# A change to a kernel

A Trainium2 kernel in raw Bass. Each change is traced through the code before it is run; then its result is given, and at the end why.

## The inputs

From the reference program:

~~~python
D_MODEL = 2048
BATCH = 1
SEQ = 512
DEPTH = 1
DEC_BATCH = 8
DEC_SEQ = 8
PAST_LEN = 512
PAGE_SIZE = 128
HEAD_DIM = 128
ATTN_HEADS = 8
DIL_GROUPS = ((128, 1), (512, 4), (2048, 16))
N_DIL = len(DIL_GROUPS)
ATTN_WIDTH = ATTN_HEADS * HEAD_DIM
QKV_WIDTH = N_DIL * ATTN_WIDTH
CHUNK = 128
GMLP_GROUPS = 8
GMLP_GROUP_DIM = 128
GMLP_WIDTH = GMLP_GROUPS * GMLP_GROUP_DIM
ROPE_THETA = 10000.0
LN_EPS = 1e-5
DN_ALPHA = float(2 * DEPTH) ** 0.25
DN_BETA = float(8 * DEPTH) ** -0.25
SPLIT_SIZES = (QKV_WIDTH, QKV_WIDTH, QKV_WIDTH, ATTN_WIDTH, GMLP_WIDTH, GMLP_WIDTH, GMLP_WIDTH, D_MODEL, D_MODEL)
SPLIT_POINTS = tuple(int(s) for s in np.cumsum(SPLIT_SIZES)[:-1])
IN_WIDTH = int(sum(SPLIT_SIZES))
kernel_name = "gated_dilated_attn_gmlp_deepnorm_step"
_drawn_inputs = setup_inputs
def setup_inputs(seed: int = 0) -> dict:
    key = jax.random.key(seed)
    ks = jax.random.split(key, 24)
    f32 = jnp.float32
    def nrm(k, shape, scale):
        return jax.random.normal(k, shape, f32) * scale
    inp = {}
    inp['x_prompt'] = nrm(ks[0], (BATCH, SEQ, D_MODEL), 1.0)
    inp['x_sample'] = nrm(ks[1], (DEC_BATCH, DEC_SEQ, D_MODEL), 1.0)
    for g, (win, _) in enumerate(DIL_GROUPS):
        keep = min(win, PAST_LEN)
        shp = (DEPTH, DEC_BATCH, keep, ATTN_HEADS, HEAD_DIM)
        inp['cache_k_w%d' % win] = nrm(ks[2 + 2 * g], shp, 1.0)
        inp['cache_v_w%d' % win] = nrm(ks[3 + 2 * g], shp, 1.0)
    inp['w_in'] = nrm(ks[8], (DEPTH, D_MODEL, IN_WIDTH), D_MODEL ** -0.5)
    inp['b_in'] = nrm(ks[9], (DEPTH, IN_WIDTH), 0.01)
    inp['w_s'] = nrm(ks[10], (DEPTH, GMLP_GROUPS, CHUNK, CHUNK), CHUNK ** -0.5)
    inp['b_s'] = 1.0 + nrm(ks[11], (DEPTH, GMLP_GROUPS, CHUNK), 0.1)
    inp['ln_v_g'] = 1.0 + nrm(ks[12], (DEPTH, GMLP_WIDTH), 0.05)
    inp['ln_v_b'] = nrm(ks[13], (DEPTH, GMLP_WIDTH), 0.02)
    inp['w_o_a'] = nrm(ks[14], (DEPTH, GMLP_WIDTH, D_MODEL), DN_BETA * GMLP_WIDTH ** -0.5)
    inp['w_o_b'] = nrm(ks[15], (DEPTH, ATTN_WIDTH, D_MODEL), DN_BETA * ATTN_WIDTH ** -0.5)
    inp['w_out'] = nrm(ks[16], (DEPTH, D_MODEL, D_MODEL), DN_BETA * D_MODEL ** -0.5)
    inp['ln_g'] = 1.0 + nrm(ks[17], (DEPTH, D_MODEL), 0.05)
    inp['ln_b'] = nrm(ks[18], (DEPTH, D_MODEL), 0.02)
    return inp
def setup_inputs(seed=0):
    import zlib
    import numpy as np
    out = dict(_drawn_inputs(seed))
    spreads = {}
    factors = {'cache_k_w128': 8.0,
     'cache_v_w128': 8.0,
     'cache_k_w512': 8.0,
     'cache_v_w512': 8.0,
     'cache_k_w2048': 8.0,
     'cache_v_w2048': 8.0,
     'b_in': 4.732,
     'b_s': 8.0,
     'ln_v_b': 2.754,
     'w_o_b': 3.869,
     'ln_b': 2.846}
    for name, (base, spread) in spreads.items():
        noise = np.random.default_rng([zlib.crc32(name.encode()), seed]).standard_normal(out[name].shape)
        drawn = base * np.exp(spread * noise) if base else spread * noise
        out[name] = __import__('jax').numpy.asarray(drawn.astype(out[name].dtype))
    for name, factor in factors.items():
        out[name] = (out[name] * factor).astype(out[name].dtype)
    return out
~~~

## The kernel

This version passes the check below. Parts that the changes do not touch are left out, as marked.

~~~python
from contextlib import ExitStack
import numpy as np
import concourse.bass as bass
from concourse import mybir
F32 = mybir.dt.float32
F32R = mybir.dt.float32r
ALU = mybir.AluOpType
ACT = mybir.ActivationFunctionType
P = 128
D = 2048
SEQ = 512
DEC_B = 8
DEC_T = 8
SAMP = DEC_B * DEC_T
TOK = SEQ + SAMP
HALF = TOK // 2
HEADS = 8
GROUPS = 3
# ... lines 19 to 30 left out
MASKED = -3.0e38
CACHED = 7 * P
NEW = GROUPS * SAMP
KEYS = 3 * P
# ... lines 35 to 51 left out
RING = 3
# ... lines 53 to 89 left out
def build(nc, x_t, x_res, near_k, ones_k, units_k, cache_v, w_in, bias_t, w_st, w8_t, b_s, ln_v_g, ln_v_b, w_o_a, w_o_b,
# ... lines 91 to 100 left out
    with ExitStack() as ctx:
        sem = lambda name: ctx.enter_context(nc.semaphore(name))
        top = 229344
        def sb(name, shape, at, dt=F32, end=top):
            assert at % 4 == 0 and at + 4 * int(np.prod(shape[1:])) <= end, (name, at)
            return nc.alloc_sbuf_tensor_at(name, list(shape), dt, offset=at)
        def row_of(at, end):
            place = [at]
            def put(name, *shape, dt=F32):
                size = -(-4 * int(np.prod(shape)) // 32) * 32
                place[0] += size
                return sb(name, (P,) + shape, place[0] - size, dt, end)
            return put
        base = 16512
        ident, bias, small = sb("ident", [P, P], base), sb("bias", [P, 136], base + 512), sb("small", [P, 32], base + 1056)
        QUAD = 4 * HK * HALF
        X1 = base + 1184
# ... lines 118 to 122 left out
        xh = [sb(f"xh{i}", [P, HK, HALF], X1 + i * QUAD, F32R) for i in range(7)]
        xl = [sb(f"xl{i}", [P, HK, HALF], X1 + (13 - i) * QUAD, F32R) for i in range(7)]
        xf = [sb(f"xf{i}", [P, HK, HALF], X1 + (13 - i) * QUAD) for i in range(7)]
        x_as = lambda i: xf[i][:]
        bufs = [sb(f"w_{n}", [P, HK, P], WT + i * 4096) for i, n in enumerate("abcde")]
        buf_a, buf_b, buf_c, buf_d, buf_e = bufs
        wph = [sb(f"wph{i}", [P, HK, P], WT + (5 + i) * 4096, F32R) for i in range(3)]
        wpl = [sb(f"wpl{i}", [P, HK, P], WT + (8 + i) * 4096, F32R) for i in range(3)]
        w_of = (buf_a, buf_c, buf_a, buf_e, buf_b, buf_c, buf_d)
        put = row_of(R, top)
        s1, s2, s3 = put("s1", HALF), put("s2", HALF), put("s3", HALF)
        stage0 = put("stage0", 2, TOK)
        xs = [sb(f"xs{i}", [P, HK, HALF], R + 3 * 1152 + 4608 + i * QUAD) for i in range(3)]
        stage = [stage0, put("stage1", 2, TOK)]
        rot = put("rot", 2, TOK)
        vsort = sb("vsort", [P, 4, P], R + 3 * 1152 + 2 * 4608)
# ... lines 139 to 141 left out
        xpre = sb("xpre", [P, HK, HALF], top - QUAD)
        raw = sb("raw", [P, RING, QB, P], WT)
        wh = sb("wh", [P, RING, QB, P], WT + RING * 2048, F32R)
        wl = sb("wl", [P, RING, QB, P], WT + 2 * RING * 2048, F32R)
        put = row_of(FREE, X2)
        HEAD_ROW = 2 * GROUPS * TOK + GROUPS * 5 * P + TOK
        qkv = put("qkv", 2, HEAD_ROW)
        qz = put("qz", TOK)
        far_1, far_2, otmp = put("far_1", 4, SAMP), put("far_2", SAMP), put("otmp", SAMP)
        psn, smask, sums = put("psn", GROUPS, SAMP), put("smask", KEYS + NEW), put("sums", P)
        GQ = GROUPS * TOK
        qT = [[qkv[:, p, g * TOK:(g + 1) * TOK] for g in range(GROUPS)] for p in range(2)]
        kT = [[qkv[:, p, GQ + g * TOK:GQ + (g + 1) * TOK] for g in range(GROUPS)] for p in range(2)]
        vN = [[qkv[:, p, 2 * GQ + g * 5 * P:2 * GQ + (g + 1) * 5 * P].rearrange("p (c d) -> p c d", c=5)
               for g in range(GROUPS)] for p in range(2)]
        zt = [qkv[:, p, HEAD_ROW - TOK:] for p in range(2)]
        put = row_of(R2, top)
        gstage = put("gstage", TOK)
        place_v = R2 + 2304
        cache = put("cache", 4, 7, P)
        vl = sb("vl", [P, 4, 7, P], place_v, F32R)
# ... lines 163 to 177 stand in the diff
        lnvg, lnvb = sb("lnvg", [P, WIDTH], FREE + 2 * QUAD), sb("lnvb", [P, WIDTH], FREE + 2 * QUAD + 4096)
        ybh, ybl = sb("ybh", [P, HEADS, TOK], X1, F32R), sb("ybl", [P, HEADS, TOK], X1 + 2 * QUAD, F32R)
        yah, yal = sb("yah", [P, HEADS, TOK], X2, F32R), sb("yal", [P, HEADS, TOK], X2 + 2 * QUAD, F32R)
        put = row_of(R2, R)
        ostage = put("ostage", 2, TOK)
        gbuf = put("gbuf", 4, TOK)
        mtmp = put("mtmp", TOK)
        xn = sb("xn", [P, 2, 5, P], X2 + 3 * QUAD)
        rstat, rmv, shift = put("rstat", 5, KB, 6), put("rmv", 5, 2), put("shift", 5)
        put = row_of(R, top)
        vn = put("vn", 5, WIDTH)
        wct, bsb, w8 = put("wct", HEADS, P), put("bsb", HEADS, P), put("w8", HEADS, SAMP)
        ym = put("ym", TOK)
        tri, tri8 = put("tri", P), put("tri8", SAMP)
        vstat, vmv = put("vstat", 5, 2, 6), put("vmv", 5, 2)
        mh, ml = sb("mh", [P, KB, TOK], X1, F32R), sb("ml", [P, KB, TOK], R, F32R)
        lng, lnb = sb("lng", [P, D], FREE), sb("lnb", [P, D], FREE + 8192)
        res = sb("res", [P, 5, D], FREE + 4 * QUAD)
        acc = ctx.enter_context(nc.psum_tensor("acc", [P, 2, 1024], F32))
        turn = ctx.enter_context(nc.psum_tensor("turn", [P, 2, 512], F32))
# ... lines 198 to 207 stand in the diff
        b_in = [sem(f"b_in_{n}") for n in "abcd"]
        b_sum, b_round, b_split, b_used = sem("b_sum"), sem("b_round"), sem("b_split"), sem("b_used")
        s_copied, c_added, acted = sem("s_copied"), sem("c_added"), sem("acted")
        roped, tg_done, v_sorted = sem("roped"), sem("tg_done"), sem("v_sorted")
        item_turned, item_read = sem("item_turned"), sem("item_read")
        s_stored, v_stored, q_stored = [sem("s_stored0"), sem("s_stored1")], [sem("v_stored0"), sem("v_stored1")], sem("q_stored")
        rest_zero, pre_in, pre_round, pre_split = sem("rest_zero"), sem("pre_in"), sem("pre_round"), sem("pre_split")
        w_loaded = [sem(f"w_loaded{i}") for i in range(RING)]
        w_round, w_split, w_used = sem("w_round"), sem("w_split"), sem("w_used")
        acc_read, g_stored = sem("acc_read"), sem("g_stored")
        head_in, consts = [sem("head_in0"), sem("head_in1")], sem("consts")
# ... lines 219 to 225 stand in the diff
        v_in = [sem(f"v_in{i}") for i in range(4)]
        v_round, v_split, ps_split, pv_used = sem("v_round"), sem("v_split"), sem("ps_split"), sem("pv_used")
        biased, expd, normed = sem("biased"), sem("expd"), sem("normed")
        y_done, y_stored, vector_done = sem("y_done"), sem("y_stored"), sem("vector_done")
        yb_in, yb_round, yb_split = sem("yb_in"), sem("yb_round"), sem("yb_split")
        gate_in, g_sig = [sem(f"gate_in{i}") for i in range(4)], sem("g_sig")
        merged, b_product = sem("merged"), sem("b_product")
        vn_in, lnv_in, tg_in, mix_in, mix_ready = sem("vn_in"), sem("lnv_in"), sem("tg_in"), sem("mix_in"), sem("mix_ready")
        v_var, v_sqrt, v_norm, gv_stored = sem("v_var"), sem("v_sqrt"), sem("v_norm"), sem("gv_stored")
        mixed_out, mixed_read = sem("mixed_out"), sem("mixed_read")
        y_mixed, y_ready, ya_round, ya_split = sem("y_mixed"), sem("y_ready"), sem("ya_round"), sem("ya_split")
        m_round, m_split = sem("m_round"), sem("m_split")
        out_read_acc, out_turned, out_read = sem("out_read_acc"), sem("out_turned"), sem("out_read")
        xn_in = [sem("xn_in0"), sem("xn_in1")]
        ln_in, o_var, o_sqrt = sem("ln_in"), sem("o_var"), sem("o_sqrt")
        o_norm_v, o_norm_p, o_stored = sem("o_norm_v"), sem("o_norm_p"), sem("o_stored")
        o_gained, o_centred = sem("o_gained"), sem("o_centred")
        o_scaled, o_stats = sem("o_scaled"), sem("o_stats")
        block = ctx.enter_context(nc.Block())
        ds = bass.ds
        def pair_cols(f, k):
# ... lines 247 to 358 left out
        def _(pool):
            pool.dma_start(ident[:], c_id).then_inc(tables_in, 16)
# ... lines 361 to 423 left out
            def load_queries(h):
                if h > 0:
                    pool.wait_ge(ones_sum, 8 * h)
# ... lines 427 to 429 left out
            def load_ones(h, b):
                if 8 * h + b >= 2:
                    pool.wait_ge(ones_sum, 8 * h + b - 1)
                pool.dma_start(ones[:, b % 2, :], ones_k[h, b]).then_inc(ones_in[b % 2], 16)
# ... lines 434 to 458 left out
            for dst, src in ((mask, c_mask), (smask, c_smask), (sums, c_sum)):
# ... lines 460 to 527 left out
            for n in range(6):
# ... lines 529 to 531 left out
                pool.tensor_tensor(t, t, lnb[0:tile_rows(c), cols], ALU.add).then_inc(o_norm_p, 1)
# ... lines 533 to 542 left out
        def _(pe):
            def product(p, j, r):
# ... lines 545 to 559 left out
                for k in range(HK):
                    if is_at(p, 0) and k in ((0, 4) if j == 0 else (0,)):
                        pe.wait_ge(x_split, j + 1 + (j > 0 or k == 4))
                    for t, (w, a) in enumerate(((wph, xh), (wph, xl), (wpl, xh))):
                        done = pe.matmul(bank, w[ring][:, k, :], a[x][:, k, :],
                                         start=(j in (0, 1, 3, 5) and k == 0 and t == 0),
                                         stop=(k == HK - 1 and t == 2), skip_group_check=True)
                done.then_inc(b_used, 1)
            def turn_item(b, parts):
                for c, src in enumerate(parts):
                    rows = src.shape[-1]
                    done = pe.transpose(turn[0:rows, b, c * P:(c + 1) * P], src, ident[:])
                done.then_inc(item_turned, 1)
# ... lines 573 to 601 left out
            def quarter(q, moving, ks, p, n, first, last):
# ... lines 603 to 605 left out
                for t, (w, low) in enumerate(((wh, False), (wh, True), (wl, False))):
                    for h in range(2):
                        done = pe.matmul(accv[p][:, h, :], w[:, q % RING, n, :], moving(k, h, low),
                                         start=(first and n == 0 and t == 0),
                                         stop=(last and n == QB - 1 and t == 2))
                if n == QB - 1:
                    done.then_inc(w_used, 1)
            def x_of(k, h, low):
                return (xl if low else xh)[((A11, A21), (A12, A22))[k // HK][h]][:, k % HK, :]
            def turn_blocks(f, name, pairs_):
                n = TURN_NAMES.index(name)
                if n % 2 == 0:
# ... lines 618 to 621 left out
                    if name == ("pt", 0, 0) and not is_at(f, 1):
                        pe.wait_ge(ps_split, 3 * (f - 1))
                for cols, src, rows, width in pairs_:
                    done = pe.transpose(turn[0:width, n % 2, cols:cols + rows], src, ident[0:rows, 0:rows])
                done.then_inc(turned, 1)
            def frame(f, par):
                def bank_free(name):
                    if not (is_at(f, 1) and name == "early"):
                        pe.wait_ge(score_read, score_no(f, name) - 1)
                def early_scores():
# ... lines 632 to 634 left out
                    for b in range(DEC_B):
                        pe.matmul(scp[0:SAMP, 0:P], qz[:, SAMP * b:SAMP * b + SAMP], near[:, b * P:(b + 1) * P],
                                  start=(b == 0), stop=(b == DEC_B - 1), skip_group_check=True)
                    for g in range(GROUPS):
                        done = pe.matmul(scp[0:SAMP, SEQ + g * SAMP:SEQ + (g + 1) * SAMP], qT[par][g][:, SEQ:TOK],
                                         kT[par][g][:, SEQ:TOK], start=True, stop=True)
                    done.then_inc(scored, 1)
                def far_scores():
                    bank_free("far")
                    pe.wait_ge(ones_sum, 8 * f)
                    pe.wait_ge(units_sum, 2 * f)
                    for j in range(4):
                        pe.matmul(scp[0:SAMP, SEQ + 32 * j:SEQ + 32 * j + 32], far_1[:, j, :], sums[:, 0:32],
                                  start=True, stop=True)
                    pe.matmul(scp[0:SAMP, SEQ + P:SEQ + 2 * P], far_2[:], sums[:], start=True, stop=True
                              ).then_inc(scored, 1)
                def prompt_scores(i):
                    bank_free(("qk", i))
                    cols = slice(i * P, (i + 1) * P)
                    pe.matmul(scp[:, 0:SEQ], qT[par][0][:, cols], kT[par][0][:, 0:SEQ], start=True, stop=True)
                    for g in (1, 2):
                        done = pe.matmul(scp[:, SEQ + (g - 1) * P:SEQ + g * P], qT[par][g][:, cols],
                                         kT[par][g][:, cols], start=True, stop=True)
                    done.then_inc(scored, 1)
                def prompt_out(i):
                    bank_free(("pv", i))
                    pe.wait_ge(turn_read, turn_no(f, ("pt", i, 1)))
                    for n in range(6):
                        g, tile = (0, n) if n < 4 else (n - 3, i)
                        done = pe.matmul(scp[:, 0:P], vN[par][g][:, tile, :], pt[:, n * P:(n + 1) * P],
                                         start=(n == 0), stop=(n == 5))
                    done.then_inc(scored, 1)
                def cached_out(b):
                    if b == 0:
                        bank_free("cached_pv")
# ... lines 670 to 680 stand in the diff
                    for g in range(GROUPS):
# ... lines 682 to 689 stand in the diff
                    nb = gate_block(f, u // 4)
                    if n == 0 and u % 4 == 0:
                        if is_at(f, 1) and u < 8:
                            pe.wait_ge(c_added, 4 * PAIRS_ALL)
                            pe.wait_ge(pre_split, 1)
                        else:
                            pe.wait_ge(acc_read, nb - 1)
                    quarter(QUARTERS * (f - 1) + u, x_of, range(QB * (u % 4), QB * (u % 4) + QB), (u // 4) % 2, n,
                            u % 4 == 0, u % 4 == 3)
                    for s in range(STEPS):
                        if part_of(f, s) != part:
                            continue
                        if s == SLOT_EARLY:
                            early_scores()
                        if s == SLOT_FAR:
                            far_scores()
                        for i in range(4):
                            if s == slot_turn_p(i):
                                pe.wait_ge(normed, 5 * (f - 1) + i + 1)
                                for half in range(2):
                                    turn_blocks(f, ("pt", i, half),
# ... lines 711 to 717 left out
                        if s == SLOT_PTS:
                            pe.wait_ge(normed, 5 * f)
                            turn_blocks(f, ("pts", 0), [(n_ * SAMP, ss[0:SAMP, n_ * P:(n_ + 1) * P], SAMP, P)
                                                        for n_ in range(3)])
                            turn_blocks(f, ("pts", 1), [(g * SAMP, ss[0:SAMP, KEYS + g * SAMP:KEYS + (g + 1) * SAMP],
# ... lines 723 to 729 left out
            def mix(g):
                if g == 0:
                    pe.wait_ge(v_norm, 5)
                    pe.wait_ge(mix_ready, 2)
                    pe.wait_ge(score_read, N_SC * HEADS)
                else:
                    pe.wait_ge(mixed_read, g)
                for c in range(4):
                    pe.matmul(scp[:, c * P:(c + 1) * P], vn[:, c, g * P:(g + 1) * P], wct[:, g, :],
                              start=True, stop=True)
                pe.matmul(scp[:, SEQ:SEQ + SAMP], vn[0:SAMP, 4, g * P:(g + 1) * P], w8[0:SAMP, g, :],
                          start=True, stop=True).then_inc(mixed_out, 1)
            def y_of(hi, lo):
                return lambda k, h, low: (lo if low else hi)[:, k, h * HALF:(h + 1) * HALF]
            def branch_block(q0, n, done, hi, lo, split):
                for v in range(2):
                    if v == 0 and q0 == Q_B and n < 2:
                        pe.wait_ge(acc_read, 2 * KB - 1 + n)
                    elif v == 0:
                        pe.wait_ge(merged, done + n - 1)
                    for i in range(QB):
                        if n == 0:
                            pe.wait_ge(split, QB * v + i + 1)
                        quarter(q0 + 2 * n + v, y_of(hi, lo), range(QB * v, QB * v + QB), n % 2, i,
# ... lines 754 to 762 left out
            def out_turn(n):
# ... lines 764 to 767 left out
                for c in range(4):
                    done = pe.transpose(turn[:, 0, c * P:(c + 1) * P], src[:, c * P:(c + 1) * P], ident[:])
                done.then_inc(out_turned, 1)
                pe.transpose(turn[0:SAMP, 1, 0:P], src[:, SEQ:TOK], ident[:]).then_inc(out_turned, 1)
# ... lines 772 to 783 left out
        def _(act):
            copy = lambda out, src: nc.scalar.activation(out, src, ACT.Copy)
            def round_product(p, j, r):
# ... lines 787 to 792 left out
                copy(wph[(r + j) % 3][:], w_of[j][:]).then_inc(b_round, 1)
            act.wait_ge(x_in[0], 16)
            copy(xh[A11][:, 0:4, :], xs[0][:, 0:4, :]).then_inc(x_round, 1)
            act.wait_ge(x_in[1], 16)
            copy(xh[A11][:, 4:8, :], xs[0][:, 4:8, :]).then_inc(x_round, 1)
            round_product(0, 0, 0)
            act.wait_ge(x_in[2], 16)
            copy(xh[A12][:], xs[1][:]).then_inc(x_round, 1)
            round_product(0, 1, 0)
            def round_operand(j):
                i = OPERAND[j]
                act.wait_ge(x_sum, {S2: 2, S1: 1, S3: 4, A22: 1, S4: 3}[i])
                copy(xh[i][:], x_as(i)).then_inc(x_round, 1)
            def evict(n, b, out, src):
                act.wait_ge(item_turned, n + 1)
                copy(out, src).then_inc(item_read, 1)
# ... lines 809 to 842 left out
            def pair(p, f, k, r, par, prev):
                b1, b2 = [bias[:, ds(c // P if isinstance(c, int) else pair_cols(0, k)[n] // P + f, 1)]
                          for n, c in enumerate(pair_cols(f, k))]
                last = is_at(f, 7) and k == HEAD_PAIRS - 1
                def put(out, j, sign, b, added):
                    act.wait_ge(b_used, PRODUCTS * p + j)
                    if not (isinstance(added, int) and added <= 0):
                        act.wait_ge(c_added, added)
                    nc.scalar.activation(out[:], bank_x, ACT.Identity, bias=b, scale=sign).then_inc(s_copied, 1)
# ... lines 852 to 869 left out
            copy(xh[A21][:], xpre[:]).then_inc(pre_round, 1)
            def rounded(q):
# ... lines 872 to 876 left out
                copy(wh[:, q % RING, :, :], raw[:, q % RING, :, :]).then_inc(w_round, 1)
# ... lines 878 to 880 left out
                rounded(q)
            after(1, PAIRS_ALL, ("uz", HEADS - 1, None), 0)
            after(2, PAIRS_ALL, ("uz", HEADS - 1, None), 0)
            def read_acc(q_end, p, n):
                act.wait_ge(w_used, q_end)
                if n > 0:
                    act.wait_ge(g_stored, 16 * n)
                else:
                    act.wait_ge(b_used, PRODUCTS * PAIRS_ALL)
                nc.scalar.activation(gstage[:].rearrange("p (h c) -> p h c", h=2), accv[p], ACT.Identity,
                                     bias=bias[:, ds(COL_GA // P + n, 1)]).then_inc(acc_read, 1)
            def frame(f, par):
                def turn_out(name):
                    n = TURN_NAMES.index(name)
                    bank = n % 2
                    act.wait_ge(turned, turn_no(f, name))
                    if name[0] == "pt":
                        i, half = name[1:]
                        if half == 0 and i > 0:
                            act.wait_ge(scored, signal_no(f, ("pv", i - 1)))
                        out, src = ((pt[:, 0:4 * P], turn[:, bank, :]) if half == 0
# ... lines 902 to 911 stand in the diff
                    copy(out, src).then_inc(turn_read, 1)
                def round_values(b):
                    slot = b % 4
                    act.wait_ge(v_in[slot], 16 * (2 * (f - 1) + b // 4 + 1))
                    if b == 0:
                        act.wait_ge(turned, turn_no(f, ("pt", 3, 1)))
                    elif b == 1:
                        act.wait_ge(scored, signal_no(f, ("pv", 3)))
                    else:
                        act.wait_ge(pv_used, 8 * (f - 1) + b - 1)
                    copy(vh[b % 2][:], cache[:, slot, :, :]).then_inc(v_round, 1)
                for part in range(PARTS):
                    u, n = divmod(part, QB)
                    q = QUARTERS * (f - 1) + u
                    if n == 0:
                        ahead(q)
                        if u % 4 == 0 and not (is_at(f, 1) and u == 0):
                            read_acc(q, (u // 4 - 1) % 2, gate_block(f, u // 4) - 1)
                    for s in range(STEPS):
                        if part_of(f, s) != part:
                            continue
                        for at, name in TURNS:
                            if at == s - 1:
# ... lines 935 to 940 left out
                        if s == SLOT_FAR + 1:
                            act.wait_ge(biased, 5 * f)
                            nc.scalar.activation(ss[0:SAMP], ss[0:SAMP], ACT.Exp, bias=small[0:SAMP, 4:5],
# ... lines 944 to 969 left out
            def round_ya(g):
                act.wait_ge(y_ready, g + 1)
                copy(yah[:, g, :], ym[:]).then_inc(ya_round, 1)
# ... lines 973 to 977 left out
            for t in range(32):
# ... lines 979 to 982 left out
                elif n > 0:
                    act.wait_ge(merged, 16 + n)
                    copy(mh[:, n - 1, :], m[:, n - 1, :]).then_inc(m_round, 1)
# ... lines 986 to 993 left out
            for n in range(16):
                for u in range(4):
# ... lines 996 to 998 left out
                    if n == 0 and u == 0:
                        act.wait_ge(merged, 32)
                        copy(mh[:, 15, :], m[:, 15, :]).then_inc(m_round, 1)
# ... lines 1002 to 1013 left out
        def _(dve):
# ... lines 1015 to 1026 left out
            def low(out, src, hi):
                return v.tensor_tensor(out, src, hi.bitcast(F32), ALU.subtract)
            def split_product(p, j, r):
                dve.wait_ge(b_round, PRODUCTS * p + j + 1)
                ring = (r + j) % 3
                low(wpl[ring][:], w_of[j][:], wph[ring][:]).then_inc(b_split, 1)
            def sum_1(p):
# ... lines 1034 to 1037 left out
                v.tensor_tensor(buf_e[:], buf_a[:], buf_b[:], ALU.add).then_inc(b_sum, 1)
            def sum_3(p):
                dve.wait_ge(b_in[3], 16 * (p + 1))
                dve.wait_ge(b_sum, 4 * p + 1)
                v.tensor_tensor(buf_b[:], buf_b[:], buf_d[:], ALU.add).then_inc(b_sum, 1)
            def sum_2(p):
                dve.wait_ge(b_split, PRODUCTS * p + 1)
                dve.wait_ge(b_sum, 4 * p + 2)
                v.tensor_tensor(buf_a[:], buf_a[:], buf_b[:], ALU.add).then_inc(b_sum, 1)
            def sum_4(p):
                dve.wait_ge(b_split, PRODUCTS * p + 2)
                dve.wait_ge(b_sum, 4 * p + 3)
                v.tensor_tensor(buf_c[:], buf_c[:], buf_a[:], ALU.add).then_inc(b_sum, 1)
            for piece in range(2):
                dve.wait_ge(x_round, piece + 1)
                ks = slice(4 * piece, 4 * piece + 4)
                low(xl[A11][:, ks, :], xs[0][:, ks, :], xh[A11][:, ks, :]).then_inc(x_split, 1)
            split_product(0, 0, 0)
            dve.wait_ge(x_round, 3)
            low(xl[A12][:], xs[1][:], xh[A12][:]).then_inc(x_split, 1)
# ... lines 1058 to 1067 left out
            v.tensor_tensor(x_as(S4), xs[1][:], x_as(S2), ALU.add).then_inc(x_sum, 1)
            v.tensor_tensor(x_as(S3), xs[0][:], xs[2][:], ALU.subtract).then_inc(x_sum, 1)
            dve.wait_ge(x_sum, 4)
            def split_operand(j):
                i = OPERAND[j]
                dve.wait_ge(x_round, j + 2)
                low(xl[i][:], x_as(i), xh[i][:]).then_inc(x_split, 1)
            def add(p, par, n, w, s, col, half, used, copied):
                dve.wait_ge(b_used, used)
                dve.wait_ge(s_copied, copied)
                v.tensor_tensor(stage[par][:, col, half * HALF:(half + 1) * HALF], w, s[:], ALU.add).then_inc(c_added, 1)
            def add_12(p, par):
                add(p, par, 4, bank_w, s2, 1, 0, PRODUCTS * p + 7, 4 * p + 2)
            def after(j, p, prev, par):
# ... lines 1082 to 1085 left out
                if kind == "qk":
                    done = 4 * (GROUPS * f + g)
                    if j == 1:
                        dve.wait_ge(c_added, 4 * p)
                        if not (is_at(f, 0) and g == 0):
                            dve.wait_ge(roped, done)
# ... lines 1092 to 1094 left out
                    if j == 3:
                        dve.wait_ge(roped, done + 2)
                        v.tensor_tensor(st[:], st[:], two(cos, whole), ALU.mult).then_inc(roped, 1)
                    if j == 4:
                        dve.wait_ge(roped, done + 3)
                        v.tensor_tensor(st[:], st[:], rot[:], ALU.add).then_inc(roped, 1)
# ... lines 1101 to 1124 left out
            def pair(p, f, k, r, par, prev):
                last = is_at(f, 7) and k == HEAD_PAIRS - 1
                for j in range(PRODUCTS):
                    if is_at(p, 0) and j < 5:
                        split_operand(j + 2)
                    if j == 5:
                        add(p, par, 2, bank_w, s3, 1, 1, PRODUCTS * p + 4, 4 * p + 3)
# ... lines 1132 to 1141 left out
                    if j == 2:
                        stage_free(f, k)
                        add(p, par, 1, bank_y, s1, 0, 0, PRODUCTS * p + 2, 4 * p + 1)
# ... lines 1145 to 1148 left out
                    if j == 6:
                        add(p, par, 3, bank_z, s1, 0, 1, PRODUCTS * p + 6, 4 * p + 4)
# ... lines 1151 to 1161 left out
            low(xl[A21][:], xpre[:], xh[A21][:]).then_inc(pre_split, 1)
            def split(q):
# ... lines 1164 to 1166 left out
                low(wl[:, q % RING, :, :], raw[:, q % RING, :, :], wh[:, q % RING, :, :]).then_inc(w_split, 1)
# ... lines 1168 to 1172 left out
            def frame(f, par):
                def spread_queries(par_, landed):
                    dve.wait_ge(head_in[par_], landed)
                    v.tensor_copy(qz[:].rearrange("p (b c) -> p b c", c=SAMP + DEC_T)[:, :, 0:DEC_T],
                                  qT[par_][0][:, SEQ:TOK].rearrange("p (b t) -> p b t", b=DEC_B)).then_inc(q_spread, 1)
                def far_ones(h, b):
# ... lines 1179 to 1183 left out
                    if 8 * h + b > 0:
                        dve.wait_ge(ones_sum, 8 * h + b)
                    keys = ones[:, b % 2, :].rearrange("p (j o x) -> p j o x", j=4, o=1).broadcast_to([P, 4, 2, P])
                    rows = qb[:, b, :, :].rearrange("p t d -> p (t d)").rearrange("p (o u x) -> p o u x", o=1, u=2)
                    links.then(v.tensor_tensor(prod[:], keys, rows.broadcast_to([P, 4, 2, P]), ALU.mult))
                    v.tensor_reduce(far_1[:, :, DEC_T * b:DEC_T * b + DEC_T],
                                    prod[:].rearrange("p j u (c d) -> p j (u c) d", d=32),
                                    mybir.AxisListType.X, ALU.add).then_inc(ones_sum, 1)
                def far_units(h, half):
# ... lines 1193 to 1196 left out
                    v.tensor_reduce(far_2[:, 32 * half:32 * half + 32], qu[:].rearrange("p b t d -> p (b t) d"),
                                    mybir.AxisListType.X, ALU.add).then_inc(units_sum, 1)
# ... lines 1199 to 1204 left out
                def masked(out, scores, add_, top_):
                    return v.tensor_tensor_reduce(out, scores, add_, SCALE, MASKED, ALU.add, ALU.max, top_)
                for part in range(PARTS):
                    u, n = divmod(part, QB)
                    if n == 0:
                        ahead(QUARTERS * (f - 1) + u)
                    if f == 1 and part == 1:
                        after(3, PAIRS_ALL, ("uz", HEADS - 1, None), 0)
                        v.memset(qz[:], 0.0).then_inc(zeroed, 1)
                    if f == 1 and part == 9:
                        dve.wait_ge(zeroed, 1)
                        spread_queries(0, 64)
                        for b in range(2):
                            far_ones(0, b)
                    for s in range(STEPS):
                        if part_of(f, s) != part:
                            continue
                        for b in range(DEC_B):
                            if s == SLOT_ONES[b] and not (b < 2 and f == HEADS):
                                far_ones(f - 1 + (b < 2), b)
                        for half in range(2):
                            if s == SLOT_UNITS[half]:
                                far_units(f - 1, half)
                        if s == SLOT_EARLY + 1:
                            if f == 1:
# ... lines 1230 to 1236 stand in the diff
                                   small[0:SAMP, 2:3]).then_inc(score_read, 1)
                        for i in range(4):
                            if s == slot_qk(i) + 1:
                                if i > 0:
                                    dve.wait_ge(turned, turn_no(f, ("pt", i - 1, 1)))
                                dve.wait_ge(scored, signal_no(f, ("qk", i)))
                                links.mark(masked(sc[:, 0:SEQ], scp[:, 0:SEQ], mask[:, (3 - i) * P:(7 - i) * P],
                                                  small[:, 16:17]))
                                masked(sc[:, SEQ:], scp[:, SEQ:SEQ + 2 * P], mask[:, 7 * P:],
                                       small[:, 17:18]).then_inc(score_read, 1)
                                links.wait()
                                dve.wait_ge(score_read, score_no(f, ("qk", i)))
                                links.then(v.tensor_tensor(small[:, 18:19], small[:, 16:17], small[:, 17:18], ALU.max))
                                negate(P, 19)
                            if s == slot_turn_p(i) - 1:
                                dve.wait_ge(expd, 5 * (f - 1) + i + 1)
                                normalise(sc[:], P, 20)
                            if s == slot_pv(i) + 1:
                                dve.wait_ge(scored, signal_no(f, ("pv", i)))
                                cols = slice(i * P, (i + 1) * P)
                                v.tensor_tensor(zt[par][:, cols], scp[:, 0:P], zt[par][:, cols], ALU.mult
                                                ).then_inc(score_read, 1)
                        if s == SLOT_FAR + 1:
                            dve.wait_ge(scored, signal_no(f, "far"))
                            masked(ss[0:SAMP, P:KEYS], scp[0:SAMP, SEQ:SEQ + 2 * P], smask[0:SAMP, P:KEYS],
                                   small[0:SAMP, 1:2]).then_inc(score_read, 1)
                            links.wait()
                            dve.wait_ge(score_read, score_no(f, "far"))
                            links.then(v.tensor_reduce(small[0:SAMP, 3:4], small[0:SAMP, 0:3],
                                                       mybir.AxisListType.X, ALU.max))
                            negate(SAMP, 4)
# ... lines 1268 to 1285 stand in the diff
                                low(vl[:, b % 4, :, :], cache[:, b % 4, :, :], vh[b % 2][:]).then_inc(v_split, 1)
                        if s == 37 and f < HEADS:
                            dve.wait_ge(scored, signal_no(f, "early"))
# ... lines 1289 to 1295 stand in the diff
                            dve.wait_ge(score_read, score_no(f, "sample_out"))
                            v.tensor_tensor(zt[par][:, SEQ:TOK], otmp[:], zt[par][:, SEQ:TOK], ALU.mult).then_inc(y_done, 1)
            frames(frame)
            def split_yb(h0, h1, src):
                dve.wait_ge(yb_round, h1)
                low(ybl[:, h0:h1, :], src, ybh[:, h0:h1, :]).then_inc(yb_split, h1 - h0)
            def statistics_v(c):
                rows = tile_rows(c)
                for h in range(2):
                    links.mark(v.bn_stats(vstat[0:rows, c, h, :], vn[0:rows, c, h * 512:(h + 1) * 512]))
            def normalise_v(c):
                rows = tile_rows(c)
                t = vn[0:rows, c, :]
                links.then(v.scalar_tensor_tensor(out=t, in0=t, scalar=vmv[0:rows, c, 0:1], in1=lnvg[0:rows, :],
                                                  op0=ALU.subtract, op1=ALU.mult))
                v.scalar_tensor_tensor(out=t, in0=t, scalar=vmv[0:rows, c, 1:2], in1=lnvb[0:rows, :],
                                       op0=ALU.mult, op1=ALU.add).then_inc(v_norm, 1)
            def mixed(g):
                dve.wait_ge(mixed_out, g + 1)
                if g > 0:
                    dve.wait_ge(ya_split, g)
                bs = bsb[:, g:g + 1, :]
                v.tensor_tensor(ym[:, 0:SEQ].rearrange("p (r c i) -> p r c i", r=4, c=4),
                                scp[:, 0:SEQ].rearrange("p (c r i) -> p r c i", c=4, r=4),
                                bs.rearrange("p o (i r) -> p r o i", r=4).broadcast_to([P, 4, 4, 32]),
                                ALU.add).then_inc(y_mixed, 1)
                v.tensor_tensor(ym[:, SEQ:TOK].rearrange("p (b t) -> p b t", b=DEC_B),
                                scp[:, SEQ:SEQ + SAMP].rearrange("p (b t) -> p b t", b=DEC_B),
                                bs[:, :, 0:DEC_T].broadcast_to([P, DEC_B, DEC_T]), ALU.add).then_inc(mixed_read, 1)
# ... lines 1325 to 1329 left out
            def split_ya(g):
                dve.wait_ge(ya_round, g + 1)
                low(yal[:, g, :], ym[:], yah[:, g, :]).then_inc(ya_split, 1)
            def merge(q0, n, count):
                dve.wait_ge(g_sig, count + n + 1)
                dve.wait_ge(w_used, q0 + 2 * n + 2)
                prod = accv[n % 2]
                g2 = gbuf[:, n % 4, :].rearrange("p (h c) -> p h c", h=2)
                if count == 0:
                    v.tensor_tensor(m[:, n, :].rearrange("p (h c) -> p h c", h=2), prod, g2,
                                    ALU.mult).then_inc(merged, 1)
                else:
                    v.tensor_tensor(mtmp[:].rearrange("p (h c) -> p h c", h=2), prod, g2,
                                    ALU.mult).then_inc(b_product, 1)
                    dve.wait_ge(b_product, n + 1)
                    v.tensor_tensor(m[:, n, :], m[:, n, :], mtmp[:], ALU.add).then_inc(merged, 1)
            def split_m(n):
                dve.wait_ge(m_round, n + 1)
                low(ml[:, n, :], m[:, n, :], mh[:, n, :]).then_inc(m_split, 1)
            for t in range(32):
# ... lines 1350 to 1362 left out
                if t == 7:
# ... lines 1364 to 1368 left out
                    v.tensor_scalar(vmv[:, :, 1], vmv[:, :, 1], LN_EPS, None, ALU.add).then_inc(v_var, 1)
# ... lines 1370 to 1393 left out
            def residual(n):
                dve.wait_ge(xn_in[n % 2], 16 * (n // 2 + 1))
                for part, (rows, c0, c1) in enumerate(((P, 0, 4), (SAMP, 4, 5))):
                    dve.wait_ge(out_turned, 2 * n + part + 1)
                    v.scalar_tensor_tensor(out=res[0:rows, c0:c1, n * P:(n + 1) * P], in0=xn[0:rows, n % 2, c0:c1, :],
                                           scalar=ALPHA, in1=turn[0:rows, part, 0:(c1 - c0) * P]
                                           .rearrange("p (c d) -> p c d", d=P),
                                           op0=ALU.mult, op1=ALU.add).then_inc(out_read, 1)
# ... lines 1402 to 1427 left out
            v.tensor_scalar(rmv[:, :, 1], rmv[:, :, 1], LN_EPS, None, ALU.add).then_inc(o_var, 1)
# ... lines 1429 to 1443 left out
            def scaled(n):
# ... lines 1445 to 1447 left out
                v.scalar_tensor_tensor(out=t, in0=t, scalar=rmv[:, c, 1:2], in1=lnb[:, cols],
                                       op0=ALU.mult, op1=ALU.add).then_inc(o_norm_v, 1)
# ... lines 1450 to 1452 left out
def tables():
    i, r = np.meshgrid(np.arange(P), np.arange(4), indexing="ij")
    prompt = (4 * i + r).T.reshape(-1)
    sample = PAST + np.tile(np.arange(DEC_T), DEC_B)
# ... lines 1457 to 1464 left out
    mask = np.where(np.concatenate(strip, 1), 0.0, MASKED).astype(np.float32)
    t = np.tile(np.arange(DEC_T), DEC_B)[:, None]
    b = np.repeat(np.arange(DEC_B), DEC_T)[:, None]
# ... lines 1468 to 1471 left out
    smask = np.zeros((P, KEYS + NEW), np.float32)
    smask[:SAMP] = np.where(np.concatenate(seen, 1), 0.0, MASKED)
    at = np.arange(P) % 32 * 4 + np.arange(P) // 32
    tri = (at[:, None] <= at[None, :]).astype(np.float32)
    tri8 = ((b == b.T) & (t <= t.T)).astype(np.float32)
    return (np.concatenate([cos, cos], 0), np.concatenate([sin, -sin], 0), mask, smask, tri, tri8,
            np.eye(P, dtype=np.float32), np.tile(np.eye(32, dtype=np.float32), (4, 4)))
def laid_out(x):
# ... lines 1480 to 1492 left out
    two = x["cache_k_w2048"][0].reshape(2, 4, 32, 2, DEC_T, HEADS, 4, 32)[:, :, :, 0]
# ... lines 1494 to 1497 left out
    at = np.arange(P) % 32 * 4 + np.arange(P) // 32
    w_s = x["w_s"][0]
    w_st = w_s[:, at][:, :, at].transpose(2, 0, 1)
# ... lines 1501 to 1507 left out
def kernel(**inputs):
# ... lines 1509 to 1517 left out
    c = [given("const_" + n, a) for n, a in zip(("cos", "sin", "mask", "smask", "tri", "tri8", "id", "sum"), tables())]
# ... lines 1519 to 1525 left out
    out = [y[:SEQ][back].reshape(1, SEQ, D), y[SEQ:SEQ + SAMP].reshape(DEC_B, DEC_T, D)]
    for g, keep in enumerate(_KEEPS):
        out += [t[:SEQ][back][SEQ - keep:, g].reshape(1, 1, keep, HEADS, P) for t in (k, v)]
    for g in range(GROUPS):
        out += [t[SEQ:SEQ + SAMP, g].reshape(1, DEC_B, DEC_T, HEADS, P) for t in (k, v)]
    out.append(got["out_gv"].reshape(1, DEC_B, DEC_T, WIDTH))
    return tuple(np.ascontiguousarray(a) for a in out)
~~~

## The check

Each version is built for the chip and then run in the instruction-level simulator with its race detector on. The run must end, and the outputs must be finite and agree with the reference within bounds. A version can fail by a data race, a semaphore race, a deadlock, NaN or inf, wrong values, a read of memory that it has not written, or a refusal by the build. The simulator fills memory that was never written with NaN and refuses most reads of bytes that still belong to an earlier tile.

## Change 1, to the kernel above

~~~diff
--- before.py
+++ after.py
@@ -163,15 +163,16 @@
         near = put("near", DEC_B * P)
         qb = put("qb", DEC_B, DEC_T, 32)
         qu, units = put("qu", 4, DEC_T, 32), put("units", 4, DEC_T, 32)
-        ones, prod = put("ones", 2, 4 * P), put("prod", 4, 2, P)
+        ones = put("ones", 2, 4 * P)
+        place_prod = place_v + (28 + 8 + 16 + 8 + 8 + 8) * P * 4
+        prod, osm = put("prod", 4, 2, P), sb("osm", [2 * DEC_T, 8 * P], place_prod)
         place_s = place_v + (28 + 56) * P * 4
         vh = [put("vh0", 7, P, dt=F32R), put("vh1", 7, P, dt=F32R)]
         sc = sb("sc", [P, 6 * P], place_s)
         pt = sb("pt", [P, 6 * P], place_s + CACHED * 4)
-        place_m = place_s + 2 * CACHED * 4
-        ss, psl = put("ss", KEYS + NEW), put("psl", 7 * SAMP + 4, dt=F32R)
-        osm = sb("osm", [DEC_T, 8 * P], place_m)
-        psh, mask = put("psh", 7 * SAMP + 4, dt=F32R), put("mask", 9 * P)
+        ss, ps = put("ss", KEYS + NEW), put("ps", 7 * 2 * SAMP + 16, dt=F32R)
+        mask = put("mask", 9 * P)
+        fold = sb("fold", [2 * DEC_T, DEC_T], base + 1184 - 32)
         m = sb("m", [P, KB, TOK], FREE)
         yb_raw = sb("yb_raw", [P, HEADS - 1, TOK], FREE)
         tg = sb("tg", [P, HEADS, TOK], FREE + 4 * QUAD)
@@ -198,10 +199,11 @@
         scp = ctx.enter_context(nc.psum_tensor("scp", [P, 1024], F32))
         accv = [acc[:, p, :].rearrange("p (h c) -> p h c", h=2)[:, :, 0:HALF] for p in range(2)]
         bank_x, bank_y, bank_w, bank_z = (accv[0][:, 0, :], accv[0][:, 1, :], accv[1][:, 0, :], accv[1][:, 1, :])
-        by_unit = lambda t: t[:, SAMP:SAMP + 136].rearrange("p (u w) -> p u w", w=68)[:, :, 0:SAMP].rearrange(
-            "p u (b x) -> p u b x", x=8)[:, :, :, 0:4]
-        by_class = lambda t: t[:, 3 * SAMP:3 * SAMP + 260].rearrange("p (c w) -> p c w", w=65)[:, :, 0:SAMP].rearrange(
-            "p c (k x) -> p c k x", x=4)[:, :, :, 0]
+        by_batch = lambda low: ps[:, 0:P].rearrange("p (b x) -> p b x", x=16)[:, :, 8 * low:8 * low + 8]
+        by_unit = lambda low: ps[:, P + 8 * low:P + 8 * low + 264].rearrange("p (u w) -> p u w", w=132)[:, :, 0:P].rearrange(
+            "p u (b x) -> p u b x", x=16)[:, :, :, 0:4]
+        by_class = lambda low: ps[:, 3 * P + 8 * low:3 * P + 8 * low + 516].rearrange("p (c w) -> p c w", w=129)[
+            :, :, 0:P].rearrange("p c (b k x) -> p c b k x", k=4, x=4)[:, :, :, 0:2, 0]
         x_in = [sem(f"x_in{i}") for i in range(5)]
         x_sum, x_round, x_split = sem("x_sum"), sem("x_round"), sem("x_split")
         tables_in, rope_in = sem("tables_in"), sem("rope_in")
@@ -219,7 +221,7 @@
         near_in, q_in = sem("near_in"), sem("q_in")
         ones_in, units_in = [sem("ones_in0"), sem("ones_in1")], sem("units_in")
         ones_sum, units_sum, far_ready = sem("ones_sum"), sem("units_sum"), sem("far_ready")
-        ps_round, ps_zero = sem("ps_round"), sem("ps_zero")
+        ps_round = sem("ps_round")
         q_spread, zeroed = sem("q_spread"), sem("zeroed")
         turned, turn_read = sem("turned"), sem("turn_read")
         scored, score_read = sem("scored"), sem("score_read")
@@ -670,11 +672,10 @@
                         pe.wait_ge(ps_split, 3 * f)
                     pe.wait_ge(v_split, 8 * (f - 1) + b + 1)
                     for n in range(7):
-                        hi, lo = vh[b % 2][:, n, :], vl[:, b % 4, n, :]
-                        at = n * SAMP + DEC_T * b
-                        for t, (p, val) in enumerate(((psh, hi), (psh, lo), (psl, hi))):
-                            done = pe.matmul(scp[0:DEC_T, b * P:(b + 1) * P], p[:, at:at + DEC_T], val,
-                                             start=(n == 0 and t == 0), stop=(n == 6 and t == 2))
+                        at = 2 * (n * SAMP + DEC_T * b)
+                        for t, val in enumerate((vh[b % 2][:, n, :], vl[:, b % 4, n, :])):
+                            done = pe.matmul(scp[0:2 * DEC_T, b * P:(b + 1) * P], ps[:, at:at + 2 * DEC_T], val,
+                                             start=(n == 0 and t == 0), stop=(n == 6 and t == 1))
                     done.then_inc(pv_used, 1)
                 def sample_out():
                     bank_free("sample_out")
@@ -682,8 +683,8 @@
                         pe.matmul(scp[:, SEQ:SEQ + SAMP], vN[par][g][0:SAMP, 4, :], psn[0:SAMP, g, :],
                                   start=(g == 0), stop=(g == GROUPS - 1))
                     for b in range(DEC_B):
-                        done = pe.transpose(scp[:, DEC_T * b:DEC_T * (b + 1)], osm[:, b * P:(b + 1) * P],
-                                            ident[0:DEC_T, 0:DEC_T])
+                        done = pe.matmul(scp[:, DEC_T * b:DEC_T * (b + 1)], osm[:, b * P:(b + 1) * P], fold[:],
+                                         start=True, stop=True)
                     done.then_inc(scored, 1)
                 for part in range(PARTS):
                     u, n = divmod(part, QB)
@@ -902,10 +903,10 @@
                                     else (pt[:, 4 * P:6 * P], turn[:, bank, 0:2 * P]))
                     elif name == ("pts", 0):
                         probs = turn[:, bank, :]
-                        copy(psh[:, 0:SAMP], probs[:, 0:SAMP]).then_inc(ps_round, 1)
-                        copy(by_class(psh), probs[:, SAMP:2 * SAMP].rearrange("p (k c) -> p c k", c=4)
+                        copy(by_batch(0), probs[:, 0:SAMP].rearrange("p (b t) -> p b t", t=8)).then_inc(ps_round, 1)
+                        copy(by_class(0), probs[:, SAMP:2 * SAMP].rearrange("p (b k c) -> p c b k", k=2, c=4)
                              ).then_inc(ps_round, 1)
-                        out = by_unit(psh)
+                        out = by_unit(0)
                         src = probs[:, 2 * SAMP:3 * SAMP].rearrange("p (b u r) -> p u b r", u=2, r=4)
                     else:
                         out, src = psn[0:SAMP], turn[0:SAMP, bank, 0:NEW].rearrange("p (n c) -> p n c", n=GROUPS)
@@ -1230,7 +1231,9 @@
                                 dve.wait_ge(consts, 48)
                                 for n_ in range(2):
                                     dve.wait_ge(v_stored[n_], 16 * (VA_PAIRS + (2 - n_) * HEADS))
-                                v.memset(psh[:].bitcast(F32), 0.0).then_inc(zeroed, 1)
+                                v.memset(ps[:].bitcast(F32), 0.0).then_inc(zeroed, 1)
+                                v.tensor_tensor(fold[:], ident[0:2 * DEC_T, 0:DEC_T], ident[0:2 * DEC_T, DEC_T:2 * DEC_T],
+                                                ALU.add).then_inc(zeroed, 1)
                             dve.wait_ge(scored, signal_no(f, "early"))
                             links.mark(masked(ss[0:SAMP, 0:P], scp[0:SAMP, 0:P], smask[0:SAMP, 0:P], small[0:SAMP, 0:1]))
                             masked(ss[0:SAMP, KEYS:], scp[0:SAMP, SEQ:SEQ + NEW], smask[0:SAMP, KEYS:],
@@ -1268,18 +1271,17 @@
                         if s == SLOT_FAR + 3:
                             dve.wait_ge(expd, 5 * f)
                             normalise(ss[0:SAMP], SAMP, 5)
-                            v.memset(psl[:].bitcast(F32), 0.0).then_inc(ps_zero, 1)
                         if s == SLOT_PTS + 1:
                             b0 = TURN_NAMES.index(("pts", 0)) % 2
                             dve.wait_ge(turn_read, turn_no(f, ("pts", 1)))
                             dve.wait_ge(ps_round, 2 * f)
-                            dve.wait_ge(ps_zero, f)
                             probs = turn[:, b0, :]
-                            low(psl[:, 0:SAMP], probs[:, 0:SAMP], psh[:, 0:SAMP]).then_inc(ps_split, 1)
-                            low(by_class(psl), probs[:, SAMP:2 * SAMP].rearrange("p (k c) -> p c k", c=4),
-                                by_class(psh)).then_inc(ps_split, 1)
-                            low(by_unit(psl), probs[:, 2 * SAMP:3 * SAMP].rearrange("p (b u r) -> p u b r", u=2, r=4),
-                                by_unit(psh)).then_inc(ps_split, 1)
+                            low(by_batch(1), probs[:, 0:SAMP].rearrange("p (b t) -> p b t", t=8),
+                                by_batch(0)).then_inc(ps_split, 1)
+                            low(by_class(1), probs[:, SAMP:2 * SAMP].rearrange("p (b k c) -> p c b k", k=2, c=4),
+                                by_class(0)).then_inc(ps_split, 1)
+                            low(by_unit(1), probs[:, 2 * SAMP:3 * SAMP].rearrange("p (b u r) -> p u b r", u=2, r=4),
+                                by_unit(0)).then_inc(ps_split, 1)
                         for b in range(DEC_B):
                             if s == SLOT_VS[b]:
                                 dve.wait_ge(v_round, 8 * (f - 1) + b + 1)
@@ -1289,7 +1291,7 @@
                             spread_queries(1 - par, 64 * (f // 2 + 1))
                         if s == 39:
                             dve.wait_ge(pv_used, 8 * f)
-                            v.tensor_copy(osm[:], scp[0:DEC_T, :]).then_inc(score_read, 1)
+                            v.tensor_copy(osm[:], scp[0:2 * DEC_T, :]).then_inc(score_read, 1)
                             dve.wait_ge(scored, signal_no(f, "sample_out"))
                             links.then(v.tensor_copy(otmp[:], scp[:, SEQ:SEQ + SAMP]))
                             v.tensor_tensor(otmp[:], otmp[:], scp[:, 0:SAMP], ALU.add).then_inc(score_read, 1)
~~~

### Trace

1. Hunks in order.
- Layout: `osm` moves to `place_prod` and grows to `[16, 1024]`. `psh` and `psl` become one `ps` of 912 columns. `fold` `[16, 8]` is placed at `base + 1184 - 32`.
- Views: `by_batch`, `by_unit` and `by_class` now index `ps` with a hi/lo offset of 8.
- Semaphores: `ps_zero` goes.
- PE `cached_out`: two matmuls per `n` into `scp[0:16, ...]`, both banks.
- PE `sample_out`: transpose becomes a matmul of `osm` with `fold`.
- ACT: the pts copies use the new views.
- DVE first frame: memset of `ps`, then an add into `fold`, each incrementing `zeroed`.
- DVE `SLOT_FAR + 3`: the `psl` memset is removed. `SLOT_PTS + 1`: the lows use the new views and the `ps_zero` wait goes.
- DVE `s == 39`: copies 16 rows.

2. Addresses. From `place_v`, `cache` is 28P floats, `near` 8P, `qb` 16P, `qu` 8P, `units` 8P, `ones` 8P. So `prod` starts at 76P floats, and `place_prod = place_v + (28+8+16+8+8+8)*P*4` is 76P as well. `osm` needs 1024 floats and `prod` has 4*2*128 = 1024, so `osm` lies exactly on partitions 0 to 15 of `prod`. `place_s` at 84P still matches `vh0`. After `vh1` comes `ss`, 2304 bytes. `ps` takes 3648 bytes, a multiple of 32. The old pair took 1808 rounded to 1824 twice, also 3648. `mask` does not move and total space is unchanged.

3. Does every view hit the columns that PE reads? PE reads from `2 * (n * SAMP + DEC_T * b)` = 128n + 16b, sixteen wide. `by_batch(low)` gives 16b + 8low + t, which is n = 0. `by_unit(low)` gives 128 + 8low + 132u + 16b + r: u=0 is n=1, tokens 0..3; u=1 is 256 + 16b + 8low + 4 + r, n=2, tokens 4..7. `by_class(low)` gives 384 + 8low + 129c + 16b + 4k: for n = 3+c the offset is 16b + 8low + (4k + c), token 4k + c. The old form, 192 + 65c + 4k with k to 15, put the same token in the same class. Sources: `(b k c)` reads 8b + 4k + c, which agrees. The largest slice end is 384 + 8 + 516 = 908, under 912. The last column used is 384+8+387+112+4 = 895. Mapping correct.

4. Shapes. `by_batch` is [P,8,8] on both sides. `by_class` is [P,4,8,2] against `p c b k`, also [P,4,8,2]. That is three free dims, the count that `by_unit` has in the same tensor_tensor form; the Trainium skill's scalar-operand page describes that layout as three 3-D patterns. Legal.

5. Who keeps the other columns of `ps` zero? The `ps` memset runs once, in frame 1. The old `psl` needed a memset every frame because `osm` at `place_m` covered `ss` and most of `psl`: 1024 floats against 576 + 448. `osm` is no longer there, and ACT and DVE rewrite the same fixed columns each frame. The untouched columns stay zero, so removing the memset with its only wait is consistent.

6. Is the memset early enough and ordered? It precedes the masked `ss` write whose `score_read` increment starts the chain to `turned` and ACT's copies. It now covers the former `psl` bytes earlier than before. Those lie between `ss` and former `psh`, both written at this same point after `dve.wait_ge(consts, 48)` and the `v_stored` waits. The older occupants' exact addresses depend on `R`, which is left out, so this is a small residual.

7. `zeroed` now goes 1 (`qz`), 2 (`ps`), 3 (`fold`), all from DVE. `dve.wait_ge(zeroed, 1)` at part 9 is met by the `qz` memset first. Any unseen wait for 2 is still met only by the `ps` memset. No ambiguity.

8. `fold`. `small` has 32 columns, 128 bytes at base + 1056, ending at base + 1184, so `fold` is `small[0:16, 24:32]`. Printed uses of `small` are columns 0 to 5 and 16 to 20, with helpers starting at 20 and 5. Does anything use 24 or above? No printed line does; the helper bodies are left out. Values: `ident[0:16, 0:8] + ident[0:16, 8:16]` has 1 at rows t and t+8 of column t. `ident` was loaded under `tables_in`, and PE transposed with it before products whose `b_used` DVE waited for. Both inputs start at partition 0.

9. PE arithmetic. Rows 0..7 collect hi·(vh+vl), rows 8..15 lo·(vh+vl). `start` fires at n=0, t=0 and `stop` at n=6, t=1, so 14 matmuls per b. Each b writes its own 128 columns. b=0..3 share bank 0 and b=4..7 bank 1. The groups are sequential, and a later start clears bits but not data, as the Trainium skill's "PSUM" page states. Row t plus row t+8 adds a lo·lo term, a small improvement. Finite and within bounds.

10. `sample_out`. lhsT is `osm[0:16, 128]`, rhs `fold[0:16, 8]`, out [128, 8] at columns 8b. Both operands are F32, in SBUF, at partition 0. All 16 rows of all 1024 columns of `scp` were written by `cached_out`, so `osm` has no unwritten bytes. The final group matmul `b == 7` carries `scored`. `bank_free("sample_out")` waits for the preceding `score_read`, that of the `osm` copy. The `fold` write is many DVE instructions earlier.

11. Does `osm` collide with live `prod`? The writer of both is DVE. `far_ones` writes `prod`, then reduces it and increments `ones_sum`. At `s == 39` DVE copies `osm`, then runs `dve.wait_ge(scored, signal_no(f, "sample_out"))`, so PE's reads end before any later `far_ones`. That direction closes.

12. The other direction: a reduce still reading `prod` when the copy starts. `dve.wait_ge(pv_used, 8 * f)` implies PE saw `v_split` at 8f, a DVE increment; any `far_ones` before the last `SLOT_VS` is thereby complete. The slots are left out. If a prefetch falls between, only a same-engine read-then-write on a FIFO queue remains. The kernel does self-wait in such cases elsewhere (`ones_sum` before the multiply), so this is a residual, not a finding.

13. Last frame: `prod` was dead after `far_scores`, whereas `osm` lives to step 39. A prefetch for the mixing phase gated only on `ones_sum` would hit it. Those Pool waits are left out; in frame 8 no further `far_ones` for b < 2 runs. No printed line shows such a load.

14. Weighing. Indexing, zeroing, fold, capacity and PSUM use all close. The riskiest new access is `osm` over `prod`, closed for later writes by the `scored` wait at step 39. The remaining doubt is in unprinted slots, Pool waits and `small` columns. The forecast is a pass.

Verdict before the run: it passes the check (chance of passing: 75 in 100).

### Result

The version failed with a data race.

~~~text
RaceCondition: Single-core race (core 0)
WRITE(osm_120) without proper synchronization with prior op READ(prod_119) which is DVE instruction #1001, but this WRITE is only synchronized with DVE instructions through #1000.
Prior Instruction I-21651 : DVE TensorReduce wait:S[vector_done]>=27 out=[dt.float32@far_1_105_set+8:[[256, 128], [64, 4], [1, 8]]] in=[dt.float32@prod_119_set:[[1024, 128], [32, 32], [1, 32]]] op=AluOpType.add axis=AxisListType.X  update:S[ones_sum]++1
Current Instruction I-21653 : DVE TensorCopy wait:S[pv_used]>=8 out=[dt.float32@osm_120_set:[[1024, 16], [1, 1024]]] in=[dt.float32@scp_set:[[1024, 16], [1, 1024]]]  update:S[score_read]++1
~~~

## Trying a fix

Step 12 names this fault as a residual. `far_1` at offset 8 means `b = 1`; `pv_used` 8 means `f = 1`. The prefetched `far_ones(1, 1)` reduce reads `prod`, and `osm` lacks a wait on its tenth `ones_sum` increment: `8 * f + 2`, capped at 64.

~~~diff
--- before.py
+++ after.py
@@ -1292,4 +1292,5 @@
                         if s == 39:
                             dve.wait_ge(pv_used, 8 * f)
+                            dve.wait_ge(ones_sum, min(8 * f + 2, 8 * HEADS))
                             v.tensor_copy(osm[:], scp[0:2 * DEC_T, :]).then_inc(score_read, 1)
                             dve.wait_ge(scored, signal_no(f, "sample_out"))
~~~

The wait counts the last reduce issued before the copy, so its read of `prod` ends first. It cannot block: DVE issues both prefetches before step 39, and frame 8 has none, so 64 is already reached. Later writes of `prod` follow the `scored` wait. What stays open is a left-out Pool load over `osm` in the last frame, and left-out uses of `small` columns 24 to 31. A pass is likely. Chance of passing: 80 in 100.

The patched version passed the check.

The run confirms that one wait orders the copy after the prefetched reduce; the patched version was not run on a chip. This cures the fault and keeps the change whole. That DVE issues both prefetches before the copy rests on `SLOT_ONES`, which is left out; the message shows it for `b = 1` in frame 1, and the patched run ended without a deadlock. In frame 8 the count of 64 adds nothing, since `far_scores` already waits for it. The forecast's doubts about Pool loads and `small` raised no failure.

## Why change 1 failed

Rule, as the checker's message applies it: issue order on DVE does not order a later write after an earlier read; a wait or an explicit drain must show, directly or through other waits, that the read has completed. Before the change, `osm` lay at `place_m`, over `ss` and most of `psl`, apart from `prod`, so the reduce in `far_ones` did not read its bytes.

Harm on a chip is not settled: the Trainium skill's VectorE page measures a stale same-engine read after a write, and the order at issue here is that of a write after an earlier read.

The trace in hindsight. Step 12 went wrong in its weighing. It posed the right question and then dismissed it as "a residual, not a finding", taking FIFO issue for an order that the checker accepts, although the same step noted that the kernel waits on `ones_sum` before its own next multiply into `prod`.

It also leaned on the last `v_split` without placing the prefetch. Printed lines point to a late place: `dve.wait_ge(ones_sum, 8 * h + b)` puts `far_ones(1, 0)` after all eight of head 0, and it rewrites `far_1` columns that `far_scores` reads, so it belongs behind that read. The failing run shows that `pv_used` did not cover the reduce of `far_ones(1, 1)`.

Step 11 closed the opposite direction soundly, and step 14 rated `osm` over `prod` as the riskiest access but named only the `scored` wait for it. The index and size counts of steps 2 and 3 hold, and the patched version passed with them unchanged.

To carry over. When a change lays a buffer over another, find the last readers of the old buffer, those on the writer's own engine and prefetches for the next iteration included, and require that a wait, direct or through another engine's waits, or an explicit drain shows them finished before the first write under the new name; queue order alone did not satisfy this checker.
